# A change to a kernel

A Trainium2 kernel in Tile for eight cores. Each change is traced through the code before it is run; then its result is given, and at the end why.

## The inputs

From the reference program:

~~~python
D_MODEL = 2048
BATCH = 1
SEQ = 256
DEPTH = 1
N_META = 16
GLA_HEADS = 4
GLA_KDIM = D_MODEL // 2
GLA_VDIM = D_MODEL
GLA_DK = GLA_KDIM // GLA_HEADS
GLA_DV = GLA_VDIM // GLA_HEADS
GLA_GATE_RANK = 16
GLA_GATE_TAU = 16.0
GLA_CHUNK = 64
MLA_HEADS = D_MODEL // 128
MLA_Q_LORA = D_MODEL // 4
MLA_KV_LORA = D_MODEL // 4
MLA_NOPE = 128
MLA_ROPE = 64
MLA_QK = MLA_NOPE + MLA_ROPE
MLA_V = 128
ROPE_THETA = 10000.0
Q_BLOCK = 128
FF_HIDDEN = -(-(8 * D_MODEL) // (3 * 256)) * 256
EPS = 1e-6
IN_SPLITS = (GLA_KDIM, GLA_KDIM, GLA_VDIM, GLA_VDIM, GLA_GATE_RANK,
             MLA_Q_LORA, MLA_KV_LORA, MLA_ROPE, D_MODEL, D_MODEL)
N_IN = sum(IN_SPLITS)
kernel_name = "hybrid_gla_mla_gated_block"
_drawn_inputs = setup_float32
def setup_float32(seed: int = 0) -> dict:
    key = jax.random.key(0)
    ks = jax.random.split(key, 20)
    f32 = jnp.float32
    def nrm(k, shape, fan_in):
        return jax.random.normal(k, shape, f32) * (fan_in ** -0.5)
    def gain(k, shape):
        return 1.0 + 0.02 * jax.random.normal(k, shape, f32)
    return {
        "x": jax.random.normal(ks[0], (BATCH, SEQ, D_MODEL), f32),
        "meta_tokens": jax.random.normal(ks[1], (N_META, D_MODEL), f32),
        "norm1_g": gain(ks[2], (DEPTH, D_MODEL)),
        "w_in": nrm(ks[3], (DEPTH, D_MODEL, N_IN), D_MODEL),
        "gla_gate_w2": nrm(ks[4], (DEPTH, GLA_GATE_RANK, GLA_KDIM), GLA_GATE_RANK),
        "gla_gate_b": 0.1 * jax.random.normal(ks[5], (DEPTH, GLA_KDIM), f32),
        "gla_onorm_g": gain(ks[6], (DEPTH, GLA_DV)),
        "w_branch_a": nrm(ks[7], (DEPTH, GLA_VDIM, D_MODEL), GLA_VDIM),
        "q_a_norm_g": gain(ks[8], (DEPTH, MLA_Q_LORA)),
        "w_uq": nrm(ks[9], (DEPTH, MLA_Q_LORA, MLA_HEADS * MLA_QK), MLA_Q_LORA),
        "kv_a_norm_g": gain(ks[10], (DEPTH, MLA_KV_LORA)),
        "w_ukv": nrm(ks[11], (DEPTH, MLA_KV_LORA, MLA_HEADS * (MLA_NOPE + MLA_V)), MLA_KV_LORA),
        "q_norm_g": gain(ks[12], (DEPTH, MLA_QK)),
        "k_norm_g": gain(ks[13], (DEPTH, MLA_QK)),
        "w_branch_b": nrm(ks[14], (DEPTH, MLA_HEADS * MLA_V, D_MODEL), MLA_HEADS * MLA_V),
        "w_out": nrm(ks[15], (DEPTH, D_MODEL, D_MODEL), D_MODEL),
        "norm2_g": gain(ks[16], (DEPTH, D_MODEL)),
        "w_gate_up": nrm(ks[17], (DEPTH, D_MODEL, 2 * FF_HIDDEN), D_MODEL),
        "w_down": nrm(ks[18], (DEPTH, FF_HIDDEN, D_MODEL), FF_HIDDEN),
    }
def setup_float32(seed=0):
    import zlib
    import numpy as np
    out = dict(_drawn_inputs(seed))
    spreads = {}
    factors = {'norm1_g': 3.769,
     'gla_gate_b': 3.622,
     'gla_onorm_g': 7.954,
     'q_a_norm_g': 8.0,
     'kv_a_norm_g': 8.0,
     'q_norm_g': 8.0,
     'k_norm_g': 8.0,
     'norm2_g': 13.071}
    for name, (base, spread) in spreads.items():
        noise = np.random.default_rng([zlib.crc32(name.encode()), seed]).standard_normal(out[name].shape)
        drawn = base * np.exp(spread * noise) if base else spread * noise
        out[name] = __import__('jax').numpy.asarray(drawn.astype(out[name].dtype))
    for name, factor in factors.items():
        out[name] = (out[name] * factor).astype(out[name].dtype)
    return out
def setup_inputs():
    return {k: jnp.asarray(v).astype(jnp.bfloat16) for k, v in setup_float32(0).items()}
~~~

## The kernel

This version passes the check below. Parts that the changes do not touch are left out, as marked.

~~~python
import numpy as np
import ml_dtypes
from concourse import mybir, bass
F32, BF, FH = mybir.dt.float32, mybir.dt.bfloat16, mybir.dt.float16
AF = mybir.ActivationFunctionType
OP = mybir.AluOpType
EPS = 1e-6
ACT_SET = "natural_log_exp_and_others"
ALL = ("core_a", "core_b", "hbm")
L, NM = 272, 16
DEPTH = 2
def input_shard_spec():
    return {
        "gla_gate_w2": (None, None, ("core_a", "core_b")),
        "gla_gate_b": (None, ("core_a", "core_b")),
        "gla_onorm_g": (None, "hbm"),
        "w_branch_a": (None, None, ALL),
        "w_uq": (None, None, ALL),
        "w_ukv": (None, None, ALL),
        "w_branch_b": (None, None, ALL),
        "w_out": (None, None, ALL),
        "norm2_g": (None, ALL),
        "w_down": (None, None, ALL),
    }
# ... lines 25 to 66 left out
def kernel(tc, ins, outs):
    nc = tc.nc
    V, A, P, S, G = nc.vector, nc.scalar, nc.tensor, nc.sync, nc.gpsimd
# ... lines 70 to 84 left out
    ):
        def T(name, shape, dt, **kw):
            return sb.tile(shape, dt, name=name, **kw)
        KB = 1024
        base = {"x": 0, "x2": 0, "x3": 0, "w": 24 * KB, "w2": 24 * KB, "v": 44 * KB, "v2": 44 * KB,
                "j": 68 * KB, "h": 72 * KB, "g": 81 * KB, "t": 89 * KB, "t2": 89 * KB}
        pos = dict(base)
        size = {F32: 4, BF: 2, FH: 2}
        def E(reg, name, shape, dt, bufs=1):
            n = int(np.prod(shape[1:])) * size[dt]
            n = (n + 31) // 32 * 32
            t = ar.tile(shape, dt, name=name, offset=pos[reg], bufs=bufs)
            pos[reg] += n * bufs
            return t
        def PS(dt=F32, cols=512):
            return pp.tile([128, cols], dt, name="acc", tag="acc", bufs=8)
        def PT(dt):
            return pp.tile([128, 1024], dt, name="tp", tag="acc", bufs=8)
        def mm(o, l, r, start=True, stop=True):
            P.matmul(o, lhsT=l, rhs=r, start=start, stop=stop, skip_group_check=True)
        A.preload_act_table_set(ACT_SET)
        def rsq(o, i, eps, scale=1.0):
            A.activation(o, i, AF.Ln, bias=eps, scale=scale)
            A.activation(o, o, AF.Exp, scale=-0.5)
        wrm = T("wrm", [128, 512], BF)
        V.memset(wrm[:], 0.0)
        pair_v = V.partition_id() // 2 * 2
        chain = []
        def ld(o, i):
            d = S.dma_start(out=o, in_=i)
            if len(chain) >= DEPTH:
                tc.add_manual_dep(d.ins, chain[-DEPTH].name, mybir.DependencyInfo(
                    mybir.DependencyClass.Sync, mybir.DependencyReason.DATA), reason="few loads in flight")
            chain.append(d.ins)
        def ldk(w, v, nk, step=8):
            for k in range(0, nk, step):
                ld(w[:, k:k + step, :], v[:, k:k + step, :])
        xt = [E("x", f"x{t}", [128, 2048], BF) for t in range(2)]
        xm = E("x", "xm", [16, 2048], BF)
# ... lines 124 to 128 left out
        grow = T("grow", [32, 128], BF)
        lrow = T("lrow", [8, 128], BF)
        rrow = T("rrow", [2, 64], BF)
# ... lines 132 to 134 left out
        A.dma_start(out=ch[:], in_=ch_d[:, :])
        A.dma_start(out=grow[0:16, :], in_=ins["norm1_g"][0, :].rearrange("(k p) -> k p", p=128))
        w_in, w_gu = ins["w_in"], ins["w_gate_up"]
        def load_in(reg, name, cols, off):
            w = E(reg, name, [128, 16, cols], BF)
            ldk(w, w_in[0, :, bass.ds(off, cols)].rearrange("(k p) n -> p k n", p=128), 16, 16 if cols < 256 else 8)
            return w
# ... lines 142 to 144 left out
        G.dma_start(out=lrow[0:4, :], in_=ins["q_a_norm_g"][0, :].rearrange("(k p) -> k p", p=128))
        G.dma_start(out=lrow[4:8, :], in_=ins["kv_a_norm_g"][0, :].rearrange("(k p) -> k p", p=128))
        G.dma_start(out=cb[:], in_=cb_d[:, :])
# ... lines 148 to 150 left out
        G.dma_start(out=grow[16:18, :], in_=ins["norm2_g"][0, :].rearrange("(k p) -> k p", p=128))
        G.dma_start(out=grow[18:20, :], in_=ins["gla_gate_b"][0, :].rearrange("(k p) -> k p", p=128))
        G.dma_start(out=grow[20:22, :], in_=ins["gla_onorm_g"][0, :].rearrange("(k p) -> k p", p=128))
        G.dma_start(out=grow[22:23, :], in_=ins["q_norm_g"][0:1, 0:128])
        G.dma_start(out=grow[23:24, :], in_=ins["k_norm_g"][0:1, 0:128])
        G.dma_start(out=rrow[0:1, :], in_=ins["q_norm_g"][0:1, 128:192])
        G.dma_start(out=rrow[1:2, :], in_=ins["k_norm_g"][0:1, 128:192])
        w2 = T("w2", [128, 256], BF)
        G.dma_start(out=w2[64:80, :], in_=ins["gla_gate_w2"][0, :, :])
        wqk = load_in("w", "wqk", 256, (pid % 2) * 1024 + head * 256)
        ld(cf[:], cf_d[:, :])
        wuq = T("wuq", [128, 4, 384], BF)
        wukv = T("wukv", [128, 4, 512], BF)
# ... lines 164 to 169 left out
        def load_col(name, key):
            w = T(name, [128, 16, 256], BF)
            ldk(w, ins[key][0, :, :].rearrange("(k p) n -> p k n", p=128), 16)
            return w
# ... lines 174 to 182 left out
        identb, onesb, negm = cb[:, 0:128], cb[:, 128:256], cb[:, 256:384]
        identh, pdup, pswp = ch[:, 0:128], ch[0:64, 128:256], ch[0:64, 256:384]
        cosT, sinT, rst = cf[:, 0:272], cf[:, 272:544], cf[:, 544:816]
        onehot, sel2, selkv = c8[:, 0:1], c8[:, 1:3], c8[:, 4:132]
        selpair, sel8 = c8[:, 132:260], c8[:, 260:388]
        zg = T("zg", [128, 8, L], FH)
        lsq = T("lsq", [8, L], F32)
        qkg = E("x", "qkg", [128, 8, 2 * L], BF)
# ... lines 191 to 194 left out
        def open_c(recvs):
            cx = tc.collective(replica_groups=[list(range(8))], shared_outs=[r[:] for r in recvs], sems=len(recvs))
            cc = cx.__enter__()
            sem.update({id(r): q for r, q in zip(recvs, cc.sems)})
            cur[:] = [(cx, cc)]
        def close_c():
            cur[0][0].__exit__(None, None, None)
        def gather(dst, src, pat="R p f -> S p R f", key="repeat"):
            s = sem[id(dst)]
            cc = cur[0][1]
            inc = cc.remote_dma_broadcast_einops(dst[:], src, remote_sem=s, **{key: pat})
            cc.wait_inc(s, inc, acquire=[dst[:]])
        def warm(n):
            w = PS()
            for _ in range(n):
                mm(w[:], wrm[:, 0:128], wrm[:])
        open_c([zg, lsq, qkg])
        warm(10)
        gcol = T("gcol", [128, 32], F32)
        stat = T("stat", [128, 3, 2], F32)
        rin = T("rin", [128, 3], F32)
        dg = T("dg", [128, 3, 128], FH)
        junk = E("j", "junk", [128, 1024], BF)
        junk2 = E("j", "junk2", [128, 1024], BF)
        hT = E("h", "hT", [128, 16, L], FH)
        toks = [(xm, 16, 0), (xt[0], 128, 16), (xt[1], 128, 144)]
        gb4 = lambda k, m, n: gcol[:, k:k + m].unsqueeze(2).to_broadcast([128, m, n])
        def diag(t):
            n = toks[t][1]
            r = rin[:n, t:t + 1]
            rsq(r, r, EPS, 1 / 2048)
            A.activation(dg[:n, t, 0:n], identh[0:n, 0:n], AF.Copy, scale=r)
        def turn(t, g):
            tp = PS()
            for k in range(4):
                kk = g * 4 + k
                mm(tp[:, k * 128:(k + 1) * 128], toks[t][0][:, kk * 128:(kk + 1) * 128], dg[:, t, :])
            return tp
        def put(t, g, tp):
            V.tensor_tensor(hT[:, g * 4:g * 4 + 4, toks[t][2]:toks[t][2] + 128], tp[:].rearrange("p (k n) -> p k n", k=4),
                            gb4(g * 4, 4, 128), op=OP.mult)
        def put_a(t, g, tp):
            for k in range(4):
                kk = g * 4 + k
                A.activation(hT[:, kk, toks[t][2]:toks[t][2] + 128], tp[:, k * 128:(k + 1) * 128], AF.Copy,
                             scale=gcol[:, kk:kk + 1])
        A.activation(junk[:16, :], xm[:, 0:1024], AF.Square, accum_out=stat[:16, 0, 0:1])
        A.activation(junk[:16, :], xm[:, 1024:2048], AF.Square, accum_out=stat[:16, 0, 1:2])
        A.activation(rin[:16, 0:1], stat[:16, 0, 0:1], AF.Identity, bias=stat[:16, 0, 1:2])
        diag(0)
        gp = PS()
        mm(gp[:, 0:16], grow[0:16, :], identh[0:16, 0:16])
        for t in (1, 2):
            src = toks[t][0]
            A.activation(junk[:], src[:, 0:1024], AF.Square, accum_out=stat[:, t, 0:1])
            V.scalar_tensor_tensor(junk2[:], src[:, 1024:2048], 1.0, src[:, 1024:2048],
                                   op0=OP.mult, op1=OP.mult, accum_out=stat[:, t, 1:2])
            A.activation(rin[:, t:t + 1], stat[:, t, 0:1], AF.Identity, bias=stat[:, t, 1:2])
            diag(t)
            if t == 1:
                V.tensor_copy(gcol[:, 0:16], gp[:, 0:16])
                tm = PS()
                for k in range(16):
                    mm(tm[:, k * 16:(k + 1) * 16], xm[:, k * 128:(k + 1) * 128], dg[0:16, 0, 0:16])
        V.tensor_tensor(hT[:, :, 0:16], tm[:, 0:256].rearrange("p (k n) -> p k n", k=16), gb4(0, 16, 16), op=OP.mult)
        lrowf = T("lrowf", [8, 128], F32)
        V.tensor_copy(lrowf[:], lrow[:])
        for g in range(4):
            put(1, g, turn(1, g))
        for g in range(4):
            (put_a if g in (0, 2) else put)(2, g, turn(2, g))
        def proj(w, c0, m, n0=0):
            ps = PS()
            for k in range(16):
                mm(ps[:m, 0:L - n0], w[:, k, c0:c0 + m], hT[:, k, n0:L], k == 0, k == 15)
            return ps
        lg = PS()
        mm(lg[:, 0:1], lrowf[:], onehot)
        lgc = T("lgc", [128, 1], F32)
        V.tensor_copy(lgc[:], lg[:, 0:1])
        ps = proj(wl, 0, 128)
        zl = E("t", "zl", [128, L], FH)
        zsq = E("t", "zsq", [128, L], BF)
        V.tensor_scalar(zl[:], ps[:, 0:L], lgc[:], None, op0=OP.mult)
        A.activation(zsq[:], ps[:, 0:L], AF.Square)
        gather(zg, zl[:])
        xp = proj(wx, 0, 80)
        sp = PS()
        mm(sp[0:1, 0:L], onesb[:, 0:1], zsq[:])
        zs = T("zs", [1, L], F32)
        V.tensor_copy(zs[:], sp[0:1, 0:L])
        gather(lsq, zs[:], "R p f -> S (R p) f")
        kl = E("t", "kl", [80, L], FH)
        V.tensor_copy(kl[:], xp[0:80, 0:L])
        krq = E("t", "krq", [64, L], BF)
        A.activation(krq[:], kl[0:64, :], AF.Square)
        gt = PS()
        mm(gt[:, 0:24], grow[0:24, :], identh[0:24, 0:24])
        V.tensor_copy(gcol[:, 16:24], gt[:, 16:24])
        mm(gt[0:64, 32:34], rrow[:, :], identh[0:2, 0:2])
        rgh = T("rgh", [64, 2], FH)
        V.tensor_copy(rgh[:], gt[0:64, 32:34])
        qp = [proj(wqk, 0, 128)]
        gq, gbv, g2c = gcol[:, 22:23], gcol[:, 18:20], gcol[:, 16:18]
        s192, s512 = 192 ** 0.5, 512 ** 0.5
        gsc = T("gsc", [128, 4], F32)
        V.tensor_scalar(gsc[:, 0:1], gcol[:, 23:24], s192 * s512, None, op0=OP.mult)
        V.tensor_scalar(gsc[:, 1:3], gcol[:, 20:22], s512, None, op0=OP.mult)
        pos["u"] = pos["t"]
        b = E("t", "b", [128, 2, L], F32)
        mn = E("t", "mn", [128, 2, L], F32)
        ln = E("t", "ln", [128, 2, L], F32)
        rg = PS()
        mm(rg[:, 0:2], pdup, rgh[:])
        mm(rg[:, 2:4], pswp, rgh[:])
        rgc = T("rgc", [128, 4], F32)
        V.tensor_copy(rgc[:], rg[:, 0:4])
        for a in range(2):
            lgt = PS()
            mm(lgt[:, 0:L], w2[64:80, a * 128:(a + 1) * 128], kl[64:80, :])
            A.activation(ln[:, a, :], lgt[:, 0:L], AF.Abs, bias=gbv[:, a:a + 1])
            V.tensor_scalar(mn[:, a, :], lgt[:, 0:L], gbv[:, a:a + 1], 0.0, op0=OP.add, op1=OP.min)
        qp.append(proj(wqk, 128, 128))
        A.activation(ln[:], ln[:], AF.Exp, scale=-1.0)
        A.activation(ln[:], ln[:], AF.Ln, bias=1.0)
        V.tensor_tensor(mn[:], mn[:], ln[:], op=OP.subtract)
        for a in range(2):
            V.tensor_tensor_scan(b[:, a, :], rst, mn[:, a, :], 0.0, op0=OP.mult, op1=OP.add)
        Cq, Sq = E("t", "Cq", [128, 256], F32), E("t", "Sq", [128, 256], F32)
        Ck, Sk = E("t", "Ck", [128, L], F32), E("t", "Sk", [128, L], F32)
        G.tensor_scalar(Ck[:], cosT, rgc[:, 1:2], s192, op0=OP.mult, op1=OP.mult)
        G.tensor_scalar(Sk[:], sinT, rgc[:, 3:4], s192, op0=OP.mult, op1=OP.mult)
        G.tensor_scalar(Cq[:], cosT[:, 16:], rgc[:, 0:1], None, op0=OP.mult)
        G.tensor_scalar(Sq[:], sinT[:, 16:], rgc[:, 2:3], None, op0=OP.mult)
        wrs = T("wrs", [128, 4, 2, 2, 64], BF)
        uqv = wuq[:].rearrange("p k (h d) -> p k h d", h=2)
        for k in range(4):
            G.tensor_copy(wrs[:, k, 0], uqv[:, k, :, 128:192])
            G.tensor_copy(wrs[:, k, 1, :, 0:32], uqv[:, k, :, 160:192])
            G.tensor_copy(wrs[:, k, 1, :, 32:64], uqv[:, k, :, 128:160])
        kd_p, ks_p, kq_p = PS(), PS(), PS()
        mm(kd_p[:, 0:L], pdup, kl[0:64, :])
        mm(ks_p[:, 0:L], pswp, kl[0:64, :])
        mm(kq_p[:, 0:L], onesb[0:64, :], krq[:])
        krot, krt = E("t", "krot", [128, L], F32), E("t", "krt", [128, L], F32)
        skr = E("t", "skr", [128, L], F32)
        A.activation(skr[:], kq_p[:, 0:L], AF.Copy)
        V.tensor_tensor(krot[:], kd_p[:, 0:L], Ck[:], op=OP.mult)
        V.tensor_tensor(krt[:], ks_p[:, 0:L], Sk[:], op=OP.mult)
        eb = E("t", "eb", [128, 2, L], F32)
        ec = T("ec", [128, 2, 4], F32)
        qk = E("t", "qk", [128, 2, L], BF)
        for a in range(2):
            A.activation(eb[:, a, :], b[:, a, :], AF.Exp, scale=cs[:, 0:1])
            V.scalar_tensor_tensor(qk[:, a, :], qp[a][:, 0:L], cs[:, 1:2], eb[:, a, :], op0=OP.mult, op1=OP.mult)
        gather(qkg, qk[:].rearrange("p a f -> p (a f)"))
        A.activation(ec[:], b[:, :, 15:208:64], AF.Exp, scale=1 / 16)
        V.tensor_tensor(krot[:], krot[:], krt[:], op=OP.add)
        blk = [(0, 128), (128, 128), (256, 16)]
        rcp = PS()
        mm(rcp[:, 0:L], selkv, lsq[:])
        rcx, rc2 = E("t", "rcx", [128, L], F32), E("t", "rc2", [128, L], F32)
        rsq(rcx[:], rcp[:, 0:L], 512 * EPS)
        V.scalar_tensor_tensor(rc2[:], rcx[:], 512.0, rcx[:], op0=OP.mult, op1=OP.mult)
        tt = PS()
        for j, (s0, n) in enumerate([(16, 128), (144, 128)] + blk):
            mm(tt[:n, 2 * j:2 * j + 2], lsq[:, s0:s0 + n], sel2)
        eq = T("eq", [128, 2], F32)
        vsc = T("vsc", [128, 3], F32)
        for t in range(2):
            V.tensor_scalar(eq[:, t:t + 1], tt[:, 2 * t:2 * t + 1], 192 * EPS / 512, 192 * EPS * EPS,
                            op0=OP.mult, op1=OP.add)
        skn = E("t", "skn", [128, 2, L], BF)
        khn = E("t", "khn", [128, 2, L], FH)
        khr = E("t", "khr", [128, L], FH)
        fr = E("t", "fr", [128, 2, L], F32)
        ff = E("t", "ff", [128, 2, L], F32)
        qn = E("t", "qn", [128, 2, 256], FH)
        sqn = E("t", "sqn", [128, 2, 256], BF)
        sqr = E("t", "sqr", [128, 256], BF)
        qrt = E("t", "qrt", [128, 2, 256], F32)
        qro = E("t", "qro", [128, 256], FH)
        vm = E("t", "vm", [128, 3, 256], BF)
        vT = E("t", "vT", [128, 2, L], BF)
        vt = E("t", "vt", [128, 3, 256], BF)
        kps = []
        for h in range(2):
            kp = PS()
            kps.append(kp)
            for k in range(4):
                mm(kp[:, 0:L], wukv[:, k, h * 256:h * 256 + 128], zg[:, 4 + k, :], k == 0, k == 3)
            A.activation(skn[:, h, :], kp[:, 0:L], AF.Square)
        def kfac(h):
            s2 = PS()
            mm(s2[:, 0:L], onesb, skn[:, h, :])
            V.tensor_tensor(fr[:, h, :], s2[:, 0:L], rc2[:], op=OP.mult)
            V.tensor_tensor(fr[:, h, :], fr[:, h, :], skr[:], op=OP.add)
            rsq(fr[:, h, :], fr[:, h, :], 192 * EPS)
        def kfin(h):
            V.tensor_tensor(ff[:, h, :], fr[:, h, :], rcx[:], op=OP.mult)
            V.scalar_tensor_tensor(khn[:, h, :], kps[h][:, 0:L], gsc[:, 0:1], ff[:, h, :], op0=OP.mult, op1=OP.mult)
            hs = slice(64 * h, 64 * h + 64)
            V.tensor_tensor(khr[hs, :], krot[hs, :], fr[hs, h, :], op=OP.mult)
        def qup(h):
            ps = PS()
            for k in range(4):
                mm(ps[:, 0:256], wuq[:, k, h * 192:h * 192 + 128], zg[:, k, 16:], k == 0, k == 3)
            A.activation(sqn[:, h, :], ps[:, 0:256], AF.Square)
            V.tensor_scalar(qn[:, h, :], ps[:, 0:256], gq, None, op0=OP.mult)
        def qrope(u):
            ps = PS()
            for k in range(4):
                mm(ps[:, 0:256], wrs[:, k, u].rearrange("p h d -> p (h d)"), zg[:, k, 16:], k == 0, k == 3)
            if u == 0:
                A.activation(sqr[:], ps[:, 0:256], AF.Square)
            V.tensor_tensor(qrt[:, u, :], ps[:, 0:256], (Cq, Sq)[u][:], op=OP.mult)
        qup(0)
        kfac(0)
        qup(1)
        kfac(1)
        qrope(0)
        kfin(0)
        qrope(1)
        kfin(1)
        V.tensor_tensor(qro[:], qrt[:, 0, :], qrt[:, 1, :], op=OP.add)
        qs_p = PS()
        for t in range(2):
            for h in range(2):
                o = qs_p[:, 2 * t + h:2 * t + h + 1]
                mm(o, sqn[:, h, t * 128:(t + 1) * 128], onesb[:, 0:1], True, False)
                mm(o, sqr[:, t * 128:(t + 1) * 128], cb[:, 896 + h:897 + h], False, True)
        rq = T("rq", [128, 4], F32)
        for t in range(2):
            rsq(rq[:, 2 * t:2 * t + 2], qs_p[:, 2 * t:2 * t + 2], eq[:, t:t + 1])
        for j, (s0, n) in enumerate(blk):
            rsq(vsc[:n, j:j + 1], tt[:n, 5 + 2 * j:6 + 2 * j], 512 * EPS)
        kvv = wukv[:].rearrange("p k (h d) -> p k h d", h=2)
        for j, (s0, n) in enumerate(blk):
            ps = PS()
            for k in range(4):
                mm(ps[:n, 0:256].rearrange("p (h d) -> p h d", h=2), zg[:, 4 + k, s0:s0 + n], kvv[:, k, :, 128:256],
                   k == 0, k == 3)
            V.tensor_scalar(vm[:n, j, :], ps[:n, 0:256], vsc[:n, j:j + 1], s512, op0=OP.mult, op1=OP.mult)
        for a in range(2):
            ps = proj(wv, a * 128, 128)
            A.activation(vT[:, a, :], ps[:, 0:L], AF.Copy)
        close_c()
        oag = E("x2", "oag", [128, 8, 512], BF)
        obg = E("x2", "obg", [128, 8, 512], BF)
        mg = [E("x2", f"mg{t}", [128, 8, 256], BF) for t in range(2)]
        hgg = [E("g", f"hgg{t}", [128, 8, 256], BF) for t in range(2)]
        open_c([gsq, oag, obg, *mg, *hgg, *hsq])
        st8 = T("st8", [128, 4, 4], F32)
        pns = []
        def scores(t, h):
            nk = 144 + 128 * t
            u = 2 * t + h
            hs = slice(64 * h, 64 * h + 64)
            ts_ = slice(t * 128, (t + 1) * 128)
            sc = PS()
            mm(sc[:, 0:nk], qn[:, h, ts_], khn[:, h, 0:nk], True, False)
            mm(sc[:, 0:nk], qro[hs, ts_], khr[hs, 0:nk], False, False)
            mm(sc[:, nk - 128:nk], identb, negm, False, True)
            V.reduce_max(st8[:, u, 0:1], sc[:, 0:nk], axis=mybir.AxisListType.X)
            V.tensor_scalar(st8[:, u, 1:2], st8[:, u, 0:1], rq[:, u:u + 1], -1.0, op0=OP.mult, op1=OP.mult)
            pe = sb.tile([128, L], F32, name="pe", bufs=2)
            pn = E("t", f"pn{u}", [128, L], BF)
            A.activation(pe[:, 0:nk], sc[:, 0:nk], AF.Exp, bias=st8[:, u, 1:2], scale=rq[:, u:u + 1],
                         accum_out=st8[:, u, 2:3])
            V.reciprocal(st8[:, u, 3:4], st8[:, u, 2:3])
            V.tensor_scalar(pn[:, 0:nk], pe[:, 0:nk], st8[:, u, 3:4], None, op0=OP.mult)
            pns.append(pn)
        def attend(t, h):
            nk = 144 + 128 * t
            u = 2 * t + h
            kb = [b_ for b_ in ((0, 128), (128, 16 if t == 0 else 128), (256, 16)) if b_[0] < nk]
            tp = PT(BF)
            pT = sb.tile([128, 3, 128], BF, name="pT", bufs=2)
            for j, (s0, n) in enumerate(kb):
                P.transpose(tp[:n, j * 128:(j + 1) * 128], pns[u][:, s0:s0 + n], identb)
                A.activation(pT[:n, j, :], tp[:n, j * 128:(j + 1) * 128], AF.Copy)
            return pT, kb
        def pv(t, h, pT, kb):
            for j, (s0, n) in enumerate(kb):
                mm(ob_p[:, h * 256 + t * 128:h * 256 + (t + 1) * 128], vm[:n, j, h * 128:(h + 1) * 128],
                   pT[:n, j, :], j == 0, j == len(kb) - 1)
        scores(0, 0)
        scores(0, 1)
        loc = E("u", "loc", [128, 2, 2, L], BF)
        V.tensor_copy(loc[:].rearrange("p q a f -> p q (a f)"), qkg[:, bass.ds(pair_v, 2), :])
        kks = [E("u", f"kk{i}", [128, 2, L], BF) for i in range(4)]
        prev = loc[:, 1]
        for i in range(4):
            st, en = 16 + 64 * i, (128, 256, 256, 272)[i]
            for a in range(2):
                V.tensor_scalar(kks[i][:, a, 0:st], prev[:, a, 0:st], ec[:, a, i:i + 1], None, op0=OP.mult)
            V.tensor_copy(kks[i][:, :, st:en], loc[:, 1, :, st:en])
            prev = kks[i]
        for j, (s0, n) in enumerate(blk):
            tp = PT(BF)
            for a in range(2):
                P.transpose(tp[:n, a * 128:(a + 1) * 128], vT[:, a, s0:s0 + n], identb)
            A.activation(vt[:n, j, :], tp[:n, 0:256], AF.Copy)
        am = [E("u", "am0", [128, 256], BF), E("u", "am1", [128, 192], BF), E("u", "am2", [16, 64], BF)]
        mks = [cb[:, 384:640], cb[:, 640:832], cb[0:16, 832:896]]
        for j, (s0, n) in enumerate(blk):
# ... lines 501 to 524 left out
        rth = E("t", "rth", [128, 2, 256], F32)
        og = E("t", "og", [128, 2, 256], F32)
        def rproj(a):
            ps = proj(wr, a * 128, 128, 16)
            A.activation(rth[:, a, :], ps[:, 0:256], AF.Exp, scale=-1.0)
            V.tensor_scalar(rth[:, a, :], rth[:, a, :], 1.0, None, op0=OP.add)
            V.reciprocal(rth[:, a, :], rth[:, a, :])
            V.tensor_tensor(sr[:, a, :], ps[:, 0:256], rth[:, a, :], op=OP.mult)
            V.scalar_tensor_tensor(og[:, a, :], op_[:, a * 256:(a + 1) * 256], gsc[:, 1 + a:2 + a], sr[:, a, :],
                                   op0=OP.mult, op1=OP.mult)
        sg = T("sg", [128, 2, 2, 256], F32)
        def zproj(u, a):
            ps = proj((wza, wzb)[u], a * 128, 128, 16)
            A.activation(sg[:, u, a, :], ps[:, 0:256], AF.Exp, scale=-1.0)
            V.tensor_scalar(sg[:, u, a, :], sg[:, u, a, :], 1.0, None, op0=OP.add)
            V.reciprocal(sg[:, u, a, :], sg[:, u, a, :])
        ob_p = PS()
        rproj(0)
        a0 = attend(0, 0)
# ... lines 544 to 578 left out
        v3 = lambda ap: ap.rearrange("p (a f) -> p a f", a=2)
# ... lines 580 to 582 left out
        hg = [E("t2", f"hg{t}", [128, 256], BF) for t in range(2)]
# ... lines 584 to 603 left out
        for t in range(2):
            ps = PS()
            for a in range(2):
                o = ps[:, a * 128:(a + 1) * 128]
                mm(o, xs[:, t, a * 128:(a + 1) * 128], identb, True, False)
                for k in range(16):
                    mm(o, wo[:, k, a * 128:(a + 1) * 128], mg[t][:, k // 2, (k % 2) * 128:(k % 2 + 1) * 128],
                       False, k == 15)
                V.tensor_scalar(hg[t][:, a * 128:(a + 1) * 128], o, g2c[:, a:a + 1], None, op0=OP.mult)
            gather(hgg[t], hg[t][:])
            A.activation(hq[t][:], ps[:, 0:256], AF.Square)
            A.activation(hb[:, :, t, :], v3(ps[:, 0:256]), AF.Copy)
            sp = PS()
            for a in range(2):
                mm(sp[0:1, 0:128], onesb[:, 0:1], hq[t][:, a * 128:(a + 1) * 128], a == 0, a == 1)
            hs1 = sb.tile([1, 128], F32, name="hs1", bufs=2)
            V.tensor_copy(hs1[:], sp[0:1, 0:128])
            gather(hsq[t], hs1[:], "R p f -> S (R p) f")
        close_c()
        ag01 = [E("x3", f"ag01{t}", [128, 8, 256], BF) for t in range(2)]
        agm = E("x3", "agm", [64, 8, 256], BF)
        ag = {i: E("x3", f"ag{i}", [128, 8, 256], BF) for i in (2, 3, 4)}
        fo = [E("t2", f"fo{t}", [128, 8, 256], BF) for t in range(2)]
        rh = E("t2", "rh", [128, 256], F32)
        gs_l = [E("t2", f"gs_{q}", [128, 256], F32) for q in range(2)]
# ... lines 629 to 634 left out
        open_c([*ag01, agm, *ag.values(), *fo])
        def norm2(t):
            rp = PS()
            mm(rp[:, 0:128], sel8, hsq[t][:])
            o = rh[:, t * 128:(t + 1) * 128]
            rsq(o, rp[:, 0:128], EPS, 1 / 2048)
        def glu(q, gps, ups, r, dst, n):
            p = dst.shape[0]
            g_, u_, s_ = gs_l[q][:p, 0:n], us_l[q][:p, 0:n], si_l[q][:p, 0:n]
            V.tensor_tensor(g_, gps, r[:p], op=OP.mult)
            A.activation(s_, g_, AF.Exp, scale=-1.0)
            V.tensor_tensor(u_, ups, r[:p], op=OP.mult)
            V.tensor_scalar(s_, s_, 1.0, None, op0=OP.add)
            V.reciprocal(s_, s_)
            V.tensor_tensor(u_, u_, g_, op=OP.mult)
            V.tensor_tensor(dst, u_, s_, op=OP.mult)
        def up(w, c0, o, t):
            for k in range(16):
                mm(o, w[:, k, c0:c0 + 128], hgg[t][:, k // 2, (k % 2) * 128:(k % 2 + 1) * 128], k == 0, k == 15)
        cnt = 0
        for t in range(2):
            for i in range(2):
                ps = PS()
                up(wg1, i * 128, ps[:, 0:128], t)
                up(wg1, 256 + i * 128, ps[:, 128:256], t)
                if i == 0:
                    norm2(t)
                glu(cnt % 2, ps[:, 0:128], ps[:, 128:256], rh[:, t * 128:(t + 1) * 128],
                    act01[t][:, i * 128:(i + 1) * 128], 128)
                cnt += 1
            gather(ag01[t], act01[t][:])
        ps = PS()
# ... lines 667 to 681 left out
        for t in range(2):
            for a in range(2):
                mm(da[t][:, a * 128:(a + 1) * 128], hb[:, a, t, :], identb, a == 0, False)
        def down(t, i, last=False):
            for r in range(8):
                if i == "m":
                    l, w = agm[:, r, t * 128:(t + 1) * 128], wdm[:, r, :]
                elif i < 2:
                    l, w = ag01[t][:, r, i * 128:(i + 1) * 128], wd[:, i, r, :]
                else:
                    l, w = ag[i][:, r, t * 128:(t + 1) * 128], wd[:, i, r, :]
                mm(da[t][:, 0:256], l, w, False, last and r == 7)
# ... lines 694 to 707 left out
~~~

## The check

Each version is built for the chip and then run in the instruction-level simulator with its race detector on. The run must end, and the outputs must be finite and agree with the reference within bounds. A version can fail by a data race, a semaphore race, a deadlock, NaN or inf, wrong values, a read of memory that it has not written, or a refusal by the build. The simulator fills memory that was never written with NaN and refuses most reads of bytes that still belong to an earlier tile. Tile gives a tile its slot at its first write; tiles of one tag take their slots in the order in which the code first writes them, while other ready work may be reordered; a deadlock over slots is found when the kernel is built. The race detector takes semaphore waits and drains, with what follows from them, as order. Queue order serves between TensorE's matmuls and transposes, except in the row-tile case below; on another engine it does not order a compute instruction's write after an earlier compute instruction's read, whatever the distance. It also counts as data races, when nothing orders them, two engines on one PSUM bank and 32-partition quadrant, reads included; two matmuls from different row tiles of one tiling mode into one bank and quadrant; and two Pool instructions in which different Q7 cores both read or both write the same 16 partitions, the cores being counted from each operand's start partition. A wait on an engine's compute instruction covers its earlier compute instructions. Most reads of SBUF or PSUM bytes last written under another tensor's name are refused, padding included.

## Change 1, to the kernel above

~~~diff
--- before.py
+++ after.py
@@ -9,6 +9,7 @@
 ALL = ("core_a", "core_b", "hbm")
 L, NM = 272, 16
 DEPTH = 2
+SILU_SET = "silu_and_others"
 def input_shard_spec():
     return {
         "gla_gate_w2": (None, None, ("core_a", "core_b")),
@@ -215,15 +216,20 @@
         rin = T("rin", [128, 3], F32)
         dg = T("dg", [128, 3, 128], FH)
         junk = E("j", "junk", [128, 1024], BF)
-        junk2 = E("j", "junk2", [128, 1024], BF)
+        junk2 = E("t", "junk2", [128, 1280], BF)
+        pos["t"] = base["t"]
         hT = E("h", "hT", [128, 16, L], FH)
         toks = [(xm, 16, 0), (xt[0], 128, 16), (xt[1], 128, 144)]
         gb4 = lambda k, m, n: gcol[:, k:k + m].unsqueeze(2).to_broadcast([128, m, n])
         def diag(t):
             n = toks[t][1]
             r = rin[:n, t:t + 1]
-            rsq(r, r, EPS, 1 / 2048)
+            A.activation(r, stat[:n, t, 0:1], AF.Ln, bias=stat[:n, t, 1:2])
+            A.activation(r, r, AF.Exp, scale=-0.5, bias=float(np.log(2048) / 2))
             A.activation(dg[:n, t, 0:n], identh[0:n, 0:n], AF.Copy, scale=r)
+        def eps_in(t):
+            n = toks[t][1]
+            V.tensor_scalar(stat[:n, t, 1:2], stat[:n, t, 1:2], 2048 * EPS, None, op0=OP.add)
         def turn(t, g):
             tp = PS()
             for k in range(4):
@@ -240,32 +246,40 @@
                              scale=gcol[:, kk:kk + 1])
         A.activation(junk[:16, :], xm[:, 0:1024], AF.Square, accum_out=stat[:16, 0, 0:1])
         A.activation(junk[:16, :], xm[:, 1024:2048], AF.Square, accum_out=stat[:16, 0, 1:2])
-        A.activation(rin[:16, 0:1], stat[:16, 0, 0:1], AF.Identity, bias=stat[:16, 0, 1:2])
-        diag(0)
         gp = PS()
         mm(gp[:, 0:16], grow[0:16, :], identh[0:16, 0:16])
-        for t in (1, 2):
+        for t, c in ((1, 1024), (2, 768)):
             src = toks[t][0]
-            A.activation(junk[:], src[:, 0:1024], AF.Square, accum_out=stat[:, t, 0:1])
-            V.scalar_tensor_tensor(junk2[:], src[:, 1024:2048], 1.0, src[:, 1024:2048],
+            A.activation(junk[:, 0:c], src[:, 0:c], AF.Square, accum_out=stat[:, t, 0:1])
+            V.scalar_tensor_tensor(junk2[:, 0:2048 - c], src[:, c:2048], 1.0, src[:, c:2048],
                                    op0=OP.mult, op1=OP.mult, accum_out=stat[:, t, 1:2])
-            A.activation(rin[:, t:t + 1], stat[:, t, 0:1], AF.Identity, bias=stat[:, t, 1:2])
-            diag(t)
+            eps_in(t)
             if t == 1:
+                eps_in(0)
+                diag(1)
                 V.tensor_copy(gcol[:, 0:16], gp[:, 0:16])
-                tm = PS()
-                for k in range(16):
-                    mm(tm[:, k * 16:(k + 1) * 16], xm[:, k * 128:(k + 1) * 128], dg[0:16, 0, 0:16])
+        diag(0)
+        diag(2)
+        warm(5)
+        tp1 = [turn(1, g) for g in range(4)]
+        for g in range(3):
+            put(1, g, tp1[g])
+        put(1, 3, tp1[3])
+        warm(2)
+        tm = PS()
+        for k in range(16):
+            mm(tm[:, k * 16:(k + 1) * 16], xm[:, k * 128:(k + 1) * 128], dg[0:16, 0, 0:16])
         V.tensor_tensor(hT[:, :, 0:16], tm[:, 0:256].rearrange("p (k n) -> p k n", k=16), gb4(0, 16, 16), op=OP.mult)
+        warm(3)
+        for g in range(4):
+            (put_a if g in (0, 2) else put)(2, g, turn(2, g))
         lrowf = T("lrowf", [8, 128], F32)
         V.tensor_copy(lrowf[:], lrow[:])
-        for g in range(4):
-            put(1, g, turn(1, g))
-        for g in range(4):
-            (put_a if g in (0, 2) else put)(2, g, turn(2, g))
-        def proj(w, c0, m, n0=0):
+        def proj(w, c0, m, n0=0, mid=None):
             ps = PS()
             for k in range(16):
+                if mid and k == mid[0]:
+                    mid[1]()
                 mm(ps[:m, 0:L - n0], w[:, k, c0:c0 + m], hT[:, k, n0:L], k == 0, k == 15)
             return ps
         lg = PS()
@@ -278,6 +292,18 @@
         V.tensor_scalar(zl[:], ps[:, 0:L], lgc[:], None, op0=OP.mult)
         A.activation(zsq[:], ps[:, 0:L], AF.Square)
         gather(zg, zl[:])
+        gt = PS()
+        mm(gt[:, 0:24], grow[0:24, :], identh[0:24, 0:24])
+        V.tensor_copy(gcol[:, 16:24], gt[:, 16:24])
+        gr = PS()
+        mm(gr[0:64, 0:2], rrow[:, :], identh[0:2, 0:2])
+        rgh = T("rgh", [64, 2], FH)
+        V.tensor_copy(rgh[:], gr[0:64, 0:2])
+        gq, gbv, g2c = gcol[:, 22:23], gcol[:, 18:20], gcol[:, 16:18]
+        s192, s512 = 192 ** 0.5, 512 ** 0.5
+        gsc = T("gsc", [128, 4], F32)
+        V.tensor_scalar(gsc[:, 0:1], gcol[:, 23:24], s192, None, op0=OP.mult)
+        V.tensor_scalar(gsc[:, 1:3], gcol[:, 20:22], s512, None, op0=OP.mult)
         xp = proj(wx, 0, 80)
         sp = PS()
         mm(sp[0:1, 0:L], onesb[:, 0:1], zsq[:])
@@ -288,79 +314,69 @@
         V.tensor_copy(kl[:], xp[0:80, 0:L])
         krq = E("t", "krq", [64, L], BF)
         A.activation(krq[:], kl[0:64, :], AF.Square)
-        gt = PS()
-        mm(gt[:, 0:24], grow[0:24, :], identh[0:24, 0:24])
-        V.tensor_copy(gcol[:, 16:24], gt[:, 16:24])
-        mm(gt[0:64, 32:34], rrow[:, :], identh[0:2, 0:2])
-        rgh = T("rgh", [64, 2], FH)
-        V.tensor_copy(rgh[:], gt[0:64, 32:34])
-        qp = [proj(wqk, 0, 128)]
-        gq, gbv, g2c = gcol[:, 22:23], gcol[:, 18:20], gcol[:, 16:18]
-        s192, s512 = 192 ** 0.5, 512 ** 0.5
-        gsc = T("gsc", [128, 4], F32)
-        V.tensor_scalar(gsc[:, 0:1], gcol[:, 23:24], s192 * s512, None, op0=OP.mult)
-        V.tensor_scalar(gsc[:, 1:3], gcol[:, 20:22], s512, None, op0=OP.mult)
+        rg = PS()
+        mm(rg[:, 0:2], pdup, rgh[:])
+        mm(rg[:, 2:4], pswp, rgh[:])
+        rgc = T("rgc", [128, 4], F32)
+        V.tensor_copy(rgc[:, 0:4:2], rg[:, 0:4:2])
+        V.tensor_scalar(rgc[:, 1:4:2], rg[:, 1:4:2], s192, None, op0=OP.mult)
+        Cq, Sq = E("t", "Cq", [128, 256], F32), E("t", "Sq", [128, 256], F32)
+        Ck, Sk = E("t", "Ck", [128, L], F32), E("t", "Sk", [128, L], F32)
         pos["u"] = pos["t"]
         b = E("t", "b", [128, 2, L], F32)
         mn = E("t", "mn", [128, 2, L], F32)
         ln = E("t", "ln", [128, 2, L], F32)
-        rg = PS()
-        mm(rg[:, 0:2], pdup, rgh[:])
-        mm(rg[:, 2:4], pswp, rgh[:])
-        rgc = T("rgc", [128, 4], F32)
-        V.tensor_copy(rgc[:], rg[:, 0:4])
+        def gate_logits():
+            for a in range(2):
+                lgt = PS()
+                mm(lgt[:, 0:L], w2[64:80, a * 128:(a + 1) * 128], kl[64:80, :])
+                A.activation(ln[:, a, :], lgt[:, 0:L], AF.Abs, bias=gbv[:, a:a + 1])
+                V.tensor_scalar(mn[:, a, :], lgt[:, 0:L], gbv[:, a:a + 1], 0.0, op0=OP.add, op1=OP.min)
+                A.activation(ln[:, a, :], ln[:, a, :], AF.Exp, scale=-1.0)
+                A.activation(ln[:, a, :], ln[:, a, :], AF.Ln, bias=1.0)
+        qp = [proj(wqk, 0, 128, mid=(6, gate_logits))]
         for a in range(2):
-            lgt = PS()
-            mm(lgt[:, 0:L], w2[64:80, a * 128:(a + 1) * 128], kl[64:80, :])
-            A.activation(ln[:, a, :], lgt[:, 0:L], AF.Abs, bias=gbv[:, a:a + 1])
-            V.tensor_scalar(mn[:, a, :], lgt[:, 0:L], gbv[:, a:a + 1], 0.0, op0=OP.add, op1=OP.min)
-        qp.append(proj(wqk, 128, 128))
-        A.activation(ln[:], ln[:], AF.Exp, scale=-1.0)
-        A.activation(ln[:], ln[:], AF.Ln, bias=1.0)
-        V.tensor_tensor(mn[:], mn[:], ln[:], op=OP.subtract)
-        for a in range(2):
+            V.tensor_tensor(mn[:, a, :], mn[:, a, :], ln[:, a, :], op=OP.subtract)
             V.tensor_tensor_scan(b[:, a, :], rst, mn[:, a, :], 0.0, op0=OP.mult, op1=OP.add)
-        Cq, Sq = E("t", "Cq", [128, 256], F32), E("t", "Sq", [128, 256], F32)
-        Ck, Sk = E("t", "Ck", [128, L], F32), E("t", "Sk", [128, L], F32)
-        G.tensor_scalar(Ck[:], cosT, rgc[:, 1:2], s192, op0=OP.mult, op1=OP.mult)
-        G.tensor_scalar(Sk[:], sinT, rgc[:, 3:4], s192, op0=OP.mult, op1=OP.mult)
-        G.tensor_scalar(Cq[:], cosT[:, 16:], rgc[:, 0:1], None, op0=OP.mult)
-        G.tensor_scalar(Sq[:], sinT[:, 16:], rgc[:, 2:3], None, op0=OP.mult)
-        wrs = T("wrs", [128, 4, 2, 2, 64], BF)
-        uqv = wuq[:].rearrange("p k (h d) -> p k h d", h=2)
-        for k in range(4):
-            G.tensor_copy(wrs[:, k, 0], uqv[:, k, :, 128:192])
-            G.tensor_copy(wrs[:, k, 1, :, 0:32], uqv[:, k, :, 160:192])
-            G.tensor_copy(wrs[:, k, 1, :, 32:64], uqv[:, k, :, 128:160])
-        kd_p, ks_p, kq_p = PS(), PS(), PS()
-        mm(kd_p[:, 0:L], pdup, kl[0:64, :])
-        mm(ks_p[:, 0:L], pswp, kl[0:64, :])
-        mm(kq_p[:, 0:L], onesb[0:64, :], krq[:])
-        krot, krt = E("t", "krot", [128, L], F32), E("t", "krt", [128, L], F32)
-        skr = E("t", "skr", [128, L], F32)
-        A.activation(skr[:], kq_p[:, 0:L], AF.Copy)
-        V.tensor_tensor(krot[:], kd_p[:, 0:L], Ck[:], op=OP.mult)
-        V.tensor_tensor(krt[:], ks_p[:, 0:L], Sk[:], op=OP.mult)
         eb = E("t", "eb", [128, 2, L], F32)
         ec = T("ec", [128, 2, 4], F32)
         qk = E("t", "qk", [128, 2, L], BF)
+        A.activation(Ck[:], cosT, AF.Copy, scale=rgc[:, 1:2])
+        A.activation(Sk[:], sinT, AF.Copy, scale=rgc[:, 3:4])
+        qp.append(proj(wqk, 128, 128))
+        wrs = T("wrs", [128, 4, 2, 2, 64], BF)
+        uqv = wuq[:].rearrange("p k (h d) -> p k h d", h=2)
+        kd_p, ks_p = PS(), PS()
+        mm(kd_p[:, 0:L], pdup, kl[0:64, :])
+        mm(ks_p[:, 0:L], pswp, kl[0:64, :])
+        krot, krt = E("t", "krot", [128, L], F32), E("t", "krt", [128, L], F32)
+        V.tensor_tensor(krot[:], kd_p[:, 0:L], Ck[:], op=OP.mult)
+        V.tensor_tensor(krt[:], ks_p[:, 0:L], Sk[:], op=OP.mult)
         for a in range(2):
             A.activation(eb[:, a, :], b[:, a, :], AF.Exp, scale=cs[:, 0:1])
             V.scalar_tensor_tensor(qk[:, a, :], qp[a][:, 0:L], cs[:, 1:2], eb[:, a, :], op0=OP.mult, op1=OP.mult)
         gather(qkg, qk[:].rearrange("p a f -> p (a f)"))
         A.activation(ec[:], b[:, :, 15:208:64], AF.Exp, scale=1 / 16)
         V.tensor_tensor(krot[:], krot[:], krt[:], op=OP.add)
+        A.activation(Cq[:], cosT[:, 16:], AF.Copy, scale=rgc[:, 0:1])
+        A.activation(Sq[:], sinT[:, 16:], AF.Copy, scale=rgc[:, 2:3])
+        for h in range(2):
+            V.tensor_copy(wrs[:, :, 0, h], uqv[:, :, h, 128:192])
+            V.tensor_copy(wrs[:, :, 1, h, 0:32], uqv[:, :, h, 160:192])
+            V.tensor_copy(wrs[:, :, 1, h, 32:64], uqv[:, :, h, 128:160])
         blk = [(0, 128), (128, 128), (256, 16)]
         rcp = PS()
         mm(rcp[:, 0:L], selkv, lsq[:])
-        rcx, rc2 = E("t", "rcx", [128, L], F32), E("t", "rc2", [128, L], F32)
-        rsq(rcx[:], rcp[:, 0:L], 512 * EPS)
-        V.scalar_tensor_tensor(rc2[:], rcx[:], 512.0, rcx[:], op0=OP.mult, op1=OP.mult)
+        rcx = E("t", "rcx", [128, L], F32)
+        zgn = E("t", "zgn", [128, 4, L], FH)
+        rsq(rcx[:], rcp[:, 0:L], EPS, 1 / 512)
+        for k in (0, 2):
+            V.tensor_tensor(zgn[:, k:k + 2, :], zg[:, 4 + k:6 + k, :],
+                            rcx[:].unsqueeze(1).to_broadcast([128, 2, L]), op=OP.mult)
         tt = PS()
-        for j, (s0, n) in enumerate([(16, 128), (144, 128)] + blk):
-            mm(tt[:n, 2 * j:2 * j + 2], lsq[:, s0:s0 + n], sel2)
+        for j in range(2):
+            mm(tt[:, 2 * j:2 * j + 2], lsq[:, 16 + 128 * j:144 + 128 * j], sel2)
         eq = T("eq", [128, 2], F32)
-        vsc = T("vsc", [128, 3], F32)
         for t in range(2):
             V.tensor_scalar(eq[:, t:t + 1], tt[:, 2 * t:2 * t + 1], 192 * EPS / 512, 192 * EPS * EPS,
                             op0=OP.mult, op1=OP.add)
@@ -368,7 +384,6 @@
         khn = E("t", "khn", [128, 2, L], FH)
         khr = E("t", "khr", [128, L], FH)
         fr = E("t", "fr", [128, 2, L], F32)
-        ff = E("t", "ff", [128, 2, L], F32)
         qn = E("t", "qn", [128, 2, 256], FH)
         sqn = E("t", "sqn", [128, 2, 256], BF)
         sqr = E("t", "sqr", [128, 256], BF)
@@ -378,21 +393,19 @@
         vT = E("t", "vT", [128, 2, L], BF)
         vt = E("t", "vt", [128, 3, 256], BF)
         kps = []
-        for h in range(2):
+        def kup(h):
             kp = PS()
             kps.append(kp)
             for k in range(4):
-                mm(kp[:, 0:L], wukv[:, k, h * 256:h * 256 + 128], zg[:, 4 + k, :], k == 0, k == 3)
+                mm(kp[:, 0:L], wukv[:, k, h * 256:h * 256 + 128], zgn[:, k, :], k == 0, k == 3)
             A.activation(skn[:, h, :], kp[:, 0:L], AF.Square)
         def kfac(h):
             s2 = PS()
-            mm(s2[:, 0:L], onesb, skn[:, h, :])
-            V.tensor_tensor(fr[:, h, :], s2[:, 0:L], rc2[:], op=OP.mult)
-            V.tensor_tensor(fr[:, h, :], fr[:, h, :], skr[:], op=OP.add)
-            rsq(fr[:, h, :], fr[:, h, :], 192 * EPS)
+            mm(s2[:, 0:L], onesb[0:64, :], krq[:], True, False)
+            mm(s2[:, 0:L], onesb, skn[:, h, :], False, True)
+            rsq(fr[:, h, :], s2[:, 0:L], 192 * EPS)
         def kfin(h):
-            V.tensor_tensor(ff[:, h, :], fr[:, h, :], rcx[:], op=OP.mult)
-            V.scalar_tensor_tensor(khn[:, h, :], kps[h][:, 0:L], gsc[:, 0:1], ff[:, h, :], op0=OP.mult, op1=OP.mult)
+            V.scalar_tensor_tensor(khn[:, h, :], kps[h][:, 0:L], gsc[:, 0:1], fr[:, h, :], op0=OP.mult, op1=OP.mult)
             hs = slice(64 * h, 64 * h + 64)
             V.tensor_tensor(khr[hs, :], krot[hs, :], fr[hs, h, :], op=OP.mult)
         def qup(h):
@@ -409,13 +422,14 @@
                 A.activation(sqr[:], ps[:, 0:256], AF.Square)
             V.tensor_tensor(qrt[:, u, :], ps[:, 0:256], (Cq, Sq)[u][:], op=OP.mult)
         qup(0)
+        qup(1)
+        kup(0)
+        kup(1)
+        qrope(0)
         kfac(0)
-        qup(1)
         kfac(1)
-        qrope(0)
+        qrope(1)
         kfin(0)
-        qrope(1)
-        kfin(1)
         V.tensor_tensor(qro[:], qrt[:, 0, :], qrt[:, 1, :], op=OP.add)
         qs_p = PS()
         for t in range(2):
@@ -423,18 +437,17 @@
                 o = qs_p[:, 2 * t + h:2 * t + h + 1]
                 mm(o, sqn[:, h, t * 128:(t + 1) * 128], onesb[:, 0:1], True, False)
                 mm(o, sqr[:, t * 128:(t + 1) * 128], cb[:, 896 + h:897 + h], False, True)
+        kfin(1)
         rq = T("rq", [128, 4], F32)
         for t in range(2):
             rsq(rq[:, 2 * t:2 * t + 2], qs_p[:, 2 * t:2 * t + 2], eq[:, t:t + 1])
-        for j, (s0, n) in enumerate(blk):
-            rsq(vsc[:n, j:j + 1], tt[:n, 5 + 2 * j:6 + 2 * j], 512 * EPS)
         kvv = wukv[:].rearrange("p k (h d) -> p k h d", h=2)
         for j, (s0, n) in enumerate(blk):
             ps = PS()
             for k in range(4):
-                mm(ps[:n, 0:256].rearrange("p (h d) -> p h d", h=2), zg[:, 4 + k, s0:s0 + n], kvv[:, k, :, 128:256],
+                mm(ps[:n, 0:256].rearrange("p (h d) -> p h d", h=2), zgn[:, k, s0:s0 + n], kvv[:, k, :, 128:256],
                    k == 0, k == 3)
-            V.tensor_scalar(vm[:n, j, :], ps[:n, 0:256], vsc[:n, j:j + 1], s512, op0=OP.mult, op1=OP.mult)
+            A.activation(vm[:n, j, :], ps[:n, 0:256], AF.Copy)
         for a in range(2):
             ps = proj(wv, a * 128, 128)
             A.activation(vT[:, a, :], ps[:, 0:L], AF.Copy)
@@ -444,6 +457,16 @@
         mg = [E("x2", f"mg{t}", [128, 8, 256], BF) for t in range(2)]
         hgg = [E("g", f"hgg{t}", [128, 8, 256], BF) for t in range(2)]
         open_c([gsq, oag, obg, *mg, *hgg, *hsq])
+        loc = E("u", "loc", [128, 2, 2, L], BF)
+        V.tensor_copy(loc[:].rearrange("p q a f -> p q (a f)"), qkg[:, bass.ds(pair_v, 2), :])
+        kks = [E("u", f"kk{i}", [128, 2, L], BF) for i in range(4)]
+        prev = loc[:, 1]
+        for i in range(4):
+            st, en = 16 + 64 * i, (128, 256, 256, 272)[i]
+            for a in range(2):
+                V.tensor_scalar(kks[i][:, a, 0:st], prev[:, a, 0:st], ec[:, a, i:i + 1], None, op0=OP.mult)
+            V.tensor_copy(kks[i][:, :, st:en], loc[:, 1, :, st:en])
+            prev = kks[i]
         st8 = T("st8", [128, 4, 4], F32)
         pns = []
         def scores(t, h):
@@ -469,10 +492,11 @@
             u = 2 * t + h
             kb = [b_ for b_ in ((0, 128), (128, 16 if t == 0 else 128), (256, 16)) if b_[0] < nk]
             tp = PT(BF)
-            pT = sb.tile([128, 3, 128], BF, name="pT", bufs=2)
+            pT = sb.tile([128, 3, 128], BF, name="pT", bufs=4)
             for j, (s0, n) in enumerate(kb):
                 P.transpose(tp[:n, j * 128:(j + 1) * 128], pns[u][:, s0:s0 + n], identb)
-                A.activation(pT[:n, j, :], tp[:n, j * 128:(j + 1) * 128], AF.Copy)
+            A.activation(pT[:, 0:1 + t, :], tp[:, 0:128 * (1 + t)].rearrange("p (j f) -> p j f", f=128), AF.Copy)
+            A.activation(pT[0:16, 1 + t, :], tp[0:16, 128 * (1 + t):128 * (2 + t)], AF.Copy)
             return pT, kb
         def pv(t, h, pT, kb):
             for j, (s0, n) in enumerate(kb):
@@ -480,16 +504,6 @@
                    pT[:n, j, :], j == 0, j == len(kb) - 1)
         scores(0, 0)
         scores(0, 1)
-        loc = E("u", "loc", [128, 2, 2, L], BF)
-        V.tensor_copy(loc[:].rearrange("p q a f -> p q (a f)"), qkg[:, bass.ds(pair_v, 2), :])
-        kks = [E("u", f"kk{i}", [128, 2, L], BF) for i in range(4)]
-        prev = loc[:, 1]
-        for i in range(4):
-            st, en = 16 + 64 * i, (128, 256, 256, 272)[i]
-            for a in range(2):
-                V.tensor_scalar(kks[i][:, a, 0:st], prev[:, a, 0:st], ec[:, a, i:i + 1], None, op0=OP.mult)
-            V.tensor_copy(kks[i][:, :, st:en], loc[:, 1, :, st:en])
-            prev = kks[i]
         for j, (s0, n) in enumerate(blk):
             tp = PT(BF)
             for a in range(2):
@@ -527,8 +541,9 @@
         def rproj(a):
             ps = proj(wr, a * 128, 128, 16)
             A.activation(rth[:, a, :], ps[:, 0:256], AF.Exp, scale=-1.0)
-            V.tensor_scalar(rth[:, a, :], rth[:, a, :], 1.0, None, op0=OP.add)
-            V.reciprocal(rth[:, a, :], rth[:, a, :])
+            V.tensor_scalar(rth[:, a, :], rth[:, a, :], 1e19, None, op0=OP.min)
+            A.activation(rth[:, a, :], rth[:, a, :], AF.Ln, bias=1.0)
+            A.activation(rth[:, a, :], rth[:, a, :], AF.Exp, scale=-1.0)
             V.tensor_tensor(sr[:, a, :], ps[:, 0:256], rth[:, a, :], op=OP.mult)
             V.scalar_tensor_tensor(og[:, a, :], op_[:, a * 256:(a + 1) * 256], gsc[:, 1 + a:2 + a], sr[:, a, :],
                                    op0=OP.mult, op1=OP.mult)
@@ -536,8 +551,9 @@
         def zproj(u, a):
             ps = proj((wza, wzb)[u], a * 128, 128, 16)
             A.activation(sg[:, u, a, :], ps[:, 0:256], AF.Exp, scale=-1.0)
-            V.tensor_scalar(sg[:, u, a, :], sg[:, u, a, :], 1.0, None, op0=OP.add)
-            V.reciprocal(sg[:, u, a, :], sg[:, u, a, :])
+            V.tensor_scalar(sg[:, u, a, :], sg[:, u, a, :], 1e19, None, op0=OP.min)
+            A.activation(sg[:, u, a, :], sg[:, u, a, :], AF.Ln, bias=1.0)
+            A.activation(sg[:, u, a, :], sg[:, u, a, :], AF.Exp, scale=-1.0)
         ob_p = PS()
         rproj(0)
         a0 = attend(0, 0)
@@ -609,16 +625,19 @@
                 for k in range(16):
                     mm(o, wo[:, k, a * 128:(a + 1) * 128], mg[t][:, k // 2, (k % 2) * 128:(k % 2 + 1) * 128],
                        False, k == 15)
-                V.tensor_scalar(hg[t][:, a * 128:(a + 1) * 128], o, g2c[:, a:a + 1], None, op0=OP.mult)
+            V.tensor_tensor(v3(hg[t][:]), v3(ps[:, 0:256]), g2c.unsqueeze(2).to_broadcast([128, 2, 128]), op=OP.mult)
             gather(hgg[t], hg[t][:])
             A.activation(hq[t][:], ps[:, 0:256], AF.Square)
             A.activation(hb[:, :, t, :], v3(ps[:, 0:256]), AF.Copy)
+        def hsum(t):
             sp = PS()
             for a in range(2):
                 mm(sp[0:1, 0:128], onesb[:, 0:1], hq[t][:, a * 128:(a + 1) * 128], a == 0, a == 1)
             hs1 = sb.tile([1, 128], F32, name="hs1", bufs=2)
             V.tensor_copy(hs1[:], sp[0:1, 0:128])
             gather(hsq[t], hs1[:], "R p f -> S (R p) f")
+        hsum(0)
+        hsum(1)
         close_c()
         ag01 = [E("x3", f"ag01{t}", [128, 8, 256], BF) for t in range(2)]
         agm = E("x3", "agm", [64, 8, 256], BF)
@@ -642,11 +661,8 @@
             p = dst.shape[0]
             g_, u_, s_ = gs_l[q][:p, 0:n], us_l[q][:p, 0:n], si_l[q][:p, 0:n]
             V.tensor_tensor(g_, gps, r[:p], op=OP.mult)
-            A.activation(s_, g_, AF.Exp, scale=-1.0)
+            A.activation(s_, g_, AF.Silu)
             V.tensor_tensor(u_, ups, r[:p], op=OP.mult)
-            V.tensor_scalar(s_, s_, 1.0, None, op0=OP.add)
-            V.reciprocal(s_, s_)
-            V.tensor_tensor(u_, u_, g_, op=OP.mult)
             V.tensor_tensor(dst, u_, s_, op=OP.mult)
         def up(w, c0, o, t):
             for k in range(16):
@@ -657,8 +673,10 @@
                 ps = PS()
                 up(wg1, i * 128, ps[:, 0:128], t)
                 up(wg1, 256 + i * 128, ps[:, 128:256], t)
-                if i == 0:
-                    norm2(t)
+                if cnt == 0:
+                    norm2(0)
+                    norm2(1)
+                    A.preload_act_table_set(SILU_SET)
                 glu(cnt % 2, ps[:, 0:128], ps[:, 128:256], rh[:, t * 128:(t + 1) * 128],
                     act01[t][:, i * 128:(i + 1) * 128], 128)
                 cnt += 1
~~~

### Trace

1. The diff, hunk by hunk.
   - A name `SILU_SET` is added.
   - `junk2` moves to region "t" (1280 columns) and `pos["t"]` is reset. `diag` takes its sum through a bias operand, and `eps_in` is new.
   - The norm block is reordered: splits of 1024 and 768, `tp1`, later `tm`, three new `warm` calls. `proj` gains `mid`.
   - The gain columns (`gt`, new `gr`, `rgh`, `gsc`) move before `xp`. `gsc[:, 0:1]` loses `s512`.
   - `rgc` absorbs `s192`. Cq/Sq/Ck/Sk move in "t" and from Pool to ScalarE. Gate logits run inside `proj`, and `wrs` moves to VectorE.
   - `skr`, `rc2`, `ff`, `vsc` go; `zgn` arrives. `kfac` accumulates two matmuls. The q/k order changes, and `vm` is a Copy.
   - `loc`/`kks` move before `scores`. `pT` has 4 buffers and merged copies.
   - Sigmoids use Ln/Exp with a clamp at 1e19.
   - `hg` is one op; `hsum` follows the loop.
   - `glu` uses Silu, and both `norm2` calls precede a table preload.

2. `junk2` is 2560 bytes at 89 KB. The splits write 1024, then 2048-768 = 1280 columns, which fits. Nobody reads it. After the reset `zl`, `zsq`, `kl`, `krq` and `Cq` occupy those bytes, and each is written under its own name before its read. Both `junk2` writes precede them in the code, so no tile loses live data.

3. Norm arithmetic: is any sum used before it is complete?
   - `stat[:16,0,*]` is written by two Squares; `eps_in(0)` runs in trip t=1, and `diag(0)` comes after the loop.
   - For t=2 both accumulators and `eps_in(2)` precede `diag(2)`.
   - `Ln(s0 + (s1 + 2048*EPS))`, then `Exp(-0.5*ln + log(2048)/2)`, equals sqrt(2048/(sum+2048 eps)), the old value. The immediate bias is of the kind the code already uses (`512 * EPS`).
   - `tm` reads `dg[0:16, 0, 0:16]` after `diag(0)`. The hT columns 0..16, 16..144 and 144..272 are all written before `proj`.

4. PSUM slots: do four live `tp1` tiles starve the 8 slots? First writes run warm, `gp`, warm, four `tp1`, warm, `tm`, warm, then the t=2 turns. `gp` is drained by the `gcol` copy, which needs no later tile. Every `put` needs only `gcol` and its own tile, so each slot frees ahead of the next demand. In `proj(..., mid=(6, gate_logits))` the open bank is one slot and the two `lgt` banks are drained by ScalarE and VectorE from operands already produced. `first_mm` in an `lgt` clears its own bank only, so the six partial sums survive, as the Trainium skill states under "PSUM — Partial Sum Buffer".

5. Gain columns: `grow[0:24]` and `rrow` are filled by loads named before. `gr` is 64x2 in its own bank. `rgc[:, 0:4:2]` holds columns 0 and 2, and `rgc[:, 1:4:2]` columns 1 and 3 times `s192`. Ck and Sk read columns 1 and 3, Cq and Sq columns 0 and 2, matching the removed Pool ops. Cq/Sq are written before the first `qrope`. `wrs` for h=0 and h=1 covers u=0, and both halves of u=1; each copy is [128,4,64] or [128,4,32] on both sides.

6. Region "u": does it now cover something live? `pos["u"]` is taken after Sk. `loc` is 2176 bytes, four `kk` of 1088 make 4352, and `am` adds 512+384+128 = 1024: 7552 in all. Above it lie `b`, `mn`, `ln` (6528) and the first 1024 of `eb`. `ec` reads `b`, and `qk` reads `eb`, before `loc` in the code; `qk` lies past that range. The `am` lines are partly left out, so a later use of `eb` there cannot be seen; the printed lines show none. Before the change the same 7552 bytes ended exactly over Cq. Region "t" shrinks: 4352 bytes removed, 2176 added.

7. `loc` before `scores`: `qkg` occupies x bytes 14848..23552, under `obg` and `mg0`. The read of `qkg` still follows `open_c`, but now earlier than before, and `ec` exists. The local gathers into `obg` and `mg` lie in or after later attention code, and a peer's handshake inside `open_c` is not printed. The move only shortens the span in which `qkg` is needed.

8. `zgn`: k=0 reads zg[4:6], k=2 reads zg[6:8], writing zgn[0:2] and zgn[2:4]. `rcx` is rsqrt(mean+eps), so k arrives normalised; dropping `s512` and `rc2` balances. `kfac` sums `krq` (K=64, start) and `skn` (K=128, stop) in one bank. Are these different row tiles of one tiling mode? The K=64 and K=128 operands differ in tile size, so they are not two row tiles of one mode, and they share PE order. `fr` then matches the old sum. `vm` equals the old product, since `vsc*s512` is the same factor. `tt` columns 0..3 are the only ones still read. Magnitudes near 8 times a normal fit fp16.

9. Order qup, kup, qrope, kfac, kfin: `kps[0]` and `kps[1]` live until `kfin`; two such banks plus transient ones stay under 8. `kfin(1)` after `qs_p` waits on nothing downstream, and `khr` is complete before `scores`.

10. `attend`: for t=0 the first copy reads `tp[:, 0:128]`, block 0 with n=128, and the second reads 16 rows of block 1. For t=1 it reads blocks 0 and 1, both n=128, then 16 rows of block 2. Each byte read was transposed into. `pv` reads only `:n`, so the unwritten rows are untouched. The two extra buffers cost 1536 bytes.

11. Sigmoids: Exp gives e^-x, the clamp keeps Ln's input at 1e19 or less, and Exp(-Ln(1+e)) is 1/(1+e). The logits have a spread near 3.8, so the clamp is idle. Finite throughout.

12. `hg`: one PSUM input with an SBUF broadcast, [128,2,128] each. ScalarE and VectorE both read `ps`; Tile serialises the same-bank pair. `hsum(0)` and `hsum(1)` read `hq[t]`, distinct entries, and both run before `close_c`. Each gather waits on its own destination's semaphore, so the hgg, hgg, hsq, hsq order cannot be confused, and all cores run the same order.

13. `glu`: dst = up·r·silu(gate·r), the same product. `rh` halves are both written at cnt 0 from hsq[0] and hsq[1], already gathered. Is Silu with `silu_and_others` accepted? The Trainium skill lists Silu in "ScalarE: Activation LUTs" but not this set's name; it adds that the back end loads a set before each activation that needs one. Whether an Exp follows in the left-out tail is unseen. This remains the unproved point, a possible H.

14. Weighing: no fault follows from a printed line. The riskiest new access is `am` and `kks` over `b`..`eb`, closed by the `ec` and `qk` lines reading those tiles earlier. The residual doubts are the Silu set and the hidden lines. The forecast is a pass.

Verdict before the run: it passes the check (chance of passing: 77 in 100).

### Result

The version passed the check.

## Why change 1 passed

A near version deadlocked:

~~~text
concourse.bass_interp.DeadlockException: Deadlock detected!
Tile junk_207 (needed by I-210, InstActivation from kernel.py::245) is waiting for a slot of tag 'offset=68608 bytes=2048 bufs=1 align_bytes=32' of pool 'ar' (bufs=1); live tiles on the bytes of that tag's free slots: wzb_164.
Tile wg1_178 (needed by I-179, InstDMACopy from kernel.py::114) is waiting for a slot of tag 'offset=24576 bytes=16384 bufs=1 align_bytes=32' of pool 'ar' (bufs=1); live tiles on the bytes of that tag's free slots: wl_128, wqk_147, wv_155.
If tiles on the same bytes must be live at the same time, give one of them other bytes, for example with offset= or a larger ring window.
[cut]
~~~

From that version to this one (the hunks that bear on the fault; 5 others are left out):

~~~diff
--- before.py
+++ after.py
@@ -88,5 +89,5 @@
         KB = 1024
         base = {"x": 0, "x2": 0, "x3": 0, "w": 24 * KB, "w2": 24 * KB, "v": 44 * KB, "v2": 44 * KB,
-                "j": 67 * KB, "h": 72 * KB, "g": 81 * KB, "t": 89 * KB, "t2": 89 * KB}
+                "j": 68 * KB, "h": 72 * KB, "g": 81 * KB, "t": 89 * KB, "t2": 89 * KB}
         pos = dict(base)
         size = {F32: 4, BF: 2, FH: 2}
@@ -216,5 +217,6 @@
         dg = T("dg", [128, 3, 128], FH)
         junk = E("j", "junk", [128, 1024], BF)
-        junk2 = E("j", "junk2", [128, 1280], BF)
+        junk2 = E("t", "junk2", [128, 1280], BF)
+        pos["t"] = base["t"]
         hT = E("h", "hT", [128, 16, L], FH)
         toks = [(xm, 16, 0), (xt[0], 128, 16), (xt[1], 128, 144)]
~~~

The place most easily broken is the scratch for the norm's squares. The change widens `junk2` to 1280 columns, 2560 bytes. Region "j" runs from 68 KB to "h" at 72 KB, 4096 bytes, while `junk` (2048) plus the wider `junk2` needs 4608.

The near version kept both in "j" by starting it at 67 KB. The message's offset 68608 is 67 × 1024: `junk` waits there because `wzb` is live on its bytes. The loads of `wzb` are left out, but three 8192-byte weights from `"v": 44 * KB` would end at 68 KB, so the overlap is likely 1024 bytes.

The cycle follows from the code: `zproj` reads `wzb` through `proj`, `proj` reads `hT`, `hT` needs `dg`, and `dg` needs the Square that writes `junk`. The `wg1` line follows: `wl`, `wqk` and `wv` also wait for `proj`.

Here `"j": 68 * KB` keeps `junk` off `wzb`, and `junk2 = E("t", "junk2", [128, 1280], BF)` with `pos["t"] = base["t"]` puts the wide scratch where `zl`, `zsq`, `kl`, `krq` and `Cq` are first written later. The rule, from Tile and the message: a tile waits for live tiles on its bytes, so their release must not depend on that tile's write.

On a chip. No chip run of this version is shown, and a pass in the simulator leaves that open.

The trace in hindsight. The forecast was right, but step 14's "riskiest new access" was the `kks` and `am` overlay, not the squares' scratch. Step 2 checked `junk2` in "t" correctly; it did not ask why "j" no longer holds it.

Step 7, "under `obg` and `mg0`": `mg1` starts at 20480, so it too covers `qkg`, by 3072 bytes.
Step 8, "columns 0..3 are the only ones still read": 0..3 are written; only 0 and 2 are read.
Step 12, "Each gather waits on its own destination's semaphore": `cc.wait_inc` only declares the count; later accesses of the acquired buffer wait.

The pass settles step 13's doubt about `silu_and_others` for this check, and step 6's about hidden uses of `eb`. Steps 6, 7 and 13 rested partly on left-out lines.

To carry over. When a scratch tile at a fixed offset grows or moves, add up its region in bytes, and for each tile already live on those bytes check that its release does not depend on the scratch's own writer.
